# A change to a kernel

A Trainium2 kernel in Tile for eight cores. Each change is traced through the code before it is run; then its result is given, and at the end why.

## The inputs

From the reference program:

~~~python
D_MODEL = 1024
BATCH = 1
SEQ = 256
DEPTH = 1
CHUNK = 64
N_META = 16
POOL_WIDTH = 512
POOL_WINDOWS = (2, 4, 8, 16)
POOL_GROUPS = len(POOL_WINDOWS)
POOL_GROUP_DIM = POOL_WIDTH // POOL_GROUPS
POOL_OUT_DIM = D_MODEL // POOL_GROUPS
CONV_WIDTH = 512
CONV_KERNEL = 31
N_BRANCHES = 2
IN_COLS = POOL_WIDTH + 2 * CONV_WIDTH + N_BRANCHES * D_MODEL
N_EXPERTS = 32
TOP_K = 4
D_EXPERT = D_MODEL
SWIGLU_LIMIT = 7.0
SWIGLU_ALPHA = 1.702
MOE_BLOCK = 256
RMS_EPS = 1e-5
LN_EPS = 1e-5
kernel_name = "hybrid_pool_conformerconv_moe_block"
_drawn_inputs = setup_float32
def setup_float32(seed: int = 0) -> dict:
    key = jax.random.key(0)
    ks = jax.random.split(key, 24)
    f32 = jnp.float32
    n = lambda k, s, sc: jax.random.normal(k, s, f32) * sc
    L_ = DEPTH
    return {
        "x": n(ks[0], (BATCH, SEQ, D_MODEL), 1.0),
        "meta_tokens": n(ks[1], (N_META, D_MODEL), 1.0),
        "norm_mix_g": 1.0 + n(ks[2], (L_, D_MODEL), 0.05),
        "w_in": n(ks[3], (L_, D_MODEL, IN_COLS), D_MODEL ** -0.5),
        "b_in": n(ks[4], (L_, IN_COLS), 0.02),
        "w_pool_grp": n(ks[5], (L_, POOL_GROUPS, POOL_GROUP_DIM, POOL_OUT_DIM), POOL_GROUP_DIM ** -0.5),
        "pool_scale": 1.0 + n(ks[6], (L_, D_MODEL), 0.1),
        "w_dwconv": n(ks[7], (L_, CONV_KERNEL, CONV_WIDTH), CONV_KERNEL ** -0.5),
        "b_dwconv": n(ks[8], (L_, CONV_WIDTH), 0.02),
        "conv_ln_g": 1.0 + n(ks[9], (L_, CONV_WIDTH), 0.05),
        "conv_ln_b": n(ks[10], (L_, CONV_WIDTH), 0.02),
        "w_pw2": n(ks[11], (L_, CONV_WIDTH, D_MODEL), CONV_WIDTH ** -0.5),
        "b_pw2": n(ks[12], (L_, D_MODEL), 0.02),
        "w_out": n(ks[13], (L_, D_MODEL, D_MODEL), D_MODEL ** -0.5),
        "norm_ffn_g": 1.0 + n(ks[14], (L_, D_MODEL), 0.05),
        "router_w": n(ks[15], (L_, D_MODEL, N_EXPERTS), D_MODEL ** -0.5),
        "router_b": n(ks[16], (L_, N_EXPERTS), 0.01),
        "w_gate_up": n(ks[17], (L_, N_EXPERTS, D_MODEL, 2 * D_EXPERT), D_MODEL ** -0.5),
        "b_gate_up": n(ks[18], (L_, N_EXPERTS, 2 * D_EXPERT), 0.02),
        "w_down": n(ks[19], (L_, N_EXPERTS, D_EXPERT, D_MODEL), D_EXPERT ** -0.5),
        "b_down": n(ks[20], (L_, N_EXPERTS, D_MODEL), 0.02),
        "norm_final_g": 1.0 + n(ks[21], (D_MODEL,), 0.05),
    }
def setup_float32(seed=0):
    import zlib
    import numpy as np
    out = dict(_drawn_inputs(seed))
    spreads = {}
    factors = {'b_gate_up': 5.768, 'b_down': 6.568}
    for name, (base, spread) in spreads.items():
        noise = np.random.default_rng([zlib.crc32(name.encode()), seed]).standard_normal(out[name].shape)
        drawn = base * np.exp(spread * noise) if base else spread * noise
        out[name] = __import__('jax').numpy.asarray(drawn.astype(out[name].dtype))
    for name, factor in factors.items():
        out[name] = (out[name] * factor).astype(out[name].dtype)
    return out
def setup_inputs():
    return {k: jnp.asarray(v).astype(jnp.bfloat16) for k, v in setup_float32(0).items()}
~~~

## The kernel

This version passes the check below.

~~~python
import concourse.bass as bass
from concourse import mybir
BF = mybir.dt.bfloat16
F32 = mybir.dt.float32
HF = mybir.dt.float16
ALU = mybir.AluOpType
ACT = mybir.ActivationFunctionType
AX = mybir.AxisListType
C8 = ("core_a", "core_b", "hbm")
RG = [list(range(8))]
D = 1024
NM = 16
L = 272
NE = 4
CAP = 64
EPS = 1e-5
def input_shard_spec():
    return {
        "w_pool_grp": (None, ("core_a", "core_b"), None, "hbm"),
        "pool_scale": (None, C8),
        "w_dwconv": (None, None, C8),
        "b_dwconv": (None, C8),
        "w_pw2": (None, None, C8),
        "b_pw2": (None, C8),
        "w_out": (None, C8, None),
        "w_gate_up": (None, C8, None, None),
        "b_gate_up": (None, C8, None),
        "w_down": (None, C8, None, None),
        "b_down": (None, C8, None),
    }
def kernel(tc, ins, outs):
    nc = tc.nc
    out = outs[0]
    pid = nc.partition_id()
    def sync_dep(later, earlier, why):
        tc.add_manual_dep(
            later.ins, earlier.ins.name,
            mybir.DependencyInfo(mybir.DependencyClass.Sync, mybir.DependencyReason.DATA),
            reason=why)
    def after(later, earlier):
        tc.add_manual_dep(
            later.ins, earlier.ins.name,
            mybir.DependencyInfo(mybir.DependencyClass.NoSync, mybir.DependencyReason.DATA),
            reason="issue order")
    import contextlib
    with contextlib.ExitStack() as st:
        cst = st.enter_context(tc.tile_pool(name="cst", bufs=1))
        wp = st.enter_context(tc.tile_pool(name="wp", bufs=2))
        wpc = st.enter_context(tc.tile_pool(name="wpc", bufs=1))
        est = contextlib.ExitStack()
        sb = est.enter_context(tc.tile_pool(name="sb", bufs=1))
        c_all = cst.tile([128, 8, 128], HF, name="c_all")
        recv1 = cst.tile([128, 2048], HF, name="recv1")
        hn_all = cst.tile([128, 8, 256], HF, name="hn_all")
        g_all = cst.tile([128, 2, 32], F32, name="g_all")
        recv2 = cst.tile([128, 2048], HF, name="recv2")
        o_all = cst.tile([128, 8, 256], BF, name="o_all")
        ones = cst.tile([128, 128], BF, name="ones")
        nc.vector.memset(ones[:], 1.0)
        ident = cst.tile([128, 128], BF, name="ident")
        nc.gpsimd.affine_select(ident[:], ones[:], pattern=[[-1, 128]], base=0, channel_multiplier=1,
                                compare_op=ALU.is_equal, fill=0.0)
        identh = cst.tile([128, 128], HF, name="identh")
        nc.vector.tensor_copy(identh[:], ident[:])
        tri = cst.tile([128, 128], BF, name="tri")
        nc.gpsimd.affine_select(tri[:], ones[:], pattern=[[1, 128]], base=0, channel_multiplier=-1,
                                compare_op=ALU.is_gt, fill=0.0)
        iota1 = cst.tile([128, CAP], F32, name="iota1")
        nc.gpsimd.iota(iota1[:], pattern=[[1, CAP]], base=1, channel_multiplier=0,
                       allow_small_or_imprecise_dtypes=True)
        nhalf = cst.tile([128, 4], F32, name="nhalf")
        nc.vector.memset(nhalf[:], -0.5)
        eps1 = cst.tile([128, 1], F32, name="eps1")
        nc.vector.memset(eps1[:], EPS)
        warm = cst.tile([128, 4], F32, name="warm")
        nc.scalar.activation(warm[:], nhalf[:], ACT.Sigmoid)
        xt = [sb.tile([128, D], BF, name=f"x{i}") for i in range(2)]
        xm = sb.tile([NM, D], BF, name="xm")
        w_in = sb.tile([128, 8, 512], BF, name="w_in")
        wi = ins["w_in"][0].rearrange("(k p) n -> p k n", p=128)
        rows = sb.tile([64, 128], BF, name="rows")
        b5 = sb.tile([1, 512], BF, name="b5")
        grp = pid // 2
        nc.sync.dma_start(out=xt[0][:], in_=ins["x"][0, 0:128, :])
        nc.sync.dma_start(out=xt[1][:], in_=ins["x"][0, 128:256, :])
        nc.sync.dma_start(out=xm[:], in_=ins["meta_tokens"][:, :])
        nc.sync.dma_start(out=w_in[:, :, 128:192], in_=wi[:, :, bass.ds(512 + pid * 64, 64)])
        nc.sync.dma_start(out=w_in[:, :, 192:256], in_=wi[:, :, bass.ds(1024 + pid * 64, 64)])
        nc.sync.dma_start(out=w_in[:, :, 0:128], in_=wi[:, :, bass.ds(grp * 128, 128)])
        nc.sync.dma_start(out=w_in[:, :, 256:384], in_=wi[:, :, bass.ds(1536 + pid * 128, 128)])
        nc.sync.dma_start(out=w_in[:, :, 384:512], in_=wi[:, :, bass.ds(2560 + pid * 128, 128)])
        nc.vector.memset(rows[:], 0.0)
        nc.scalar.dma_start(out=rows[0:8, :], in_=ins["norm_mix_g"][0].rearrange("(r c) -> r c", c=128))
        nc.scalar.dma_start(out=rows[32:47, :], in_=ins["w_dwconv"][0, 0:30, :].rearrange("(r two) c -> r (two c)", two=2))
        nc.scalar.dma_start(out=rows[47:48, 0:64], in_=ins["w_dwconv"][0, 30:31, :])
        bi = ins["b_in"]
        nc.scalar.dma_start(out=b5[:, 128:256].rearrange("o (a c) -> o a c", a=2),
                            in_=bi[:, 512:1536].rearrange("o (a c) -> o a c", a=2)[:, :, bass.ds(pid * 64, 64)])
        nc.scalar.dma_start(out=b5[:, 0:128], in_=bi[:, bass.ds(grp * 128, 128)])
        nc.scalar.dma_start(out=b5[:, 256:512].rearrange("o (a c) -> o a c", a=2),
                            in_=bi[:, 1536:3584].rearrange("o (a c) -> o a c", a=2)[:, :, bass.ds(pid * 128, 128)])
        nc.gpsimd.dma_start(out=rows[16:17, :], in_=ins["pool_scale"][:, :])
        nc.gpsimd.dma_start(out=rows[17:18, :], in_=ins["b_pw2"][:, :])
        nc.gpsimd.dma_start(out=rows[8:16, :], in_=ins["norm_ffn_g"][0].rearrange("(r c) -> r c", c=128))
        bdw = sb.tile([1, 64], BF, name="bdw")
        nc.gpsimd.dma_start(out=bdw[:], in_=ins["b_dwconv"][:, :])
        w_pool = sb.tile([128, 128], BF, name="w_pool")
        nc.gpsimd.dma_start(out=w_pool[:], in_=ins["w_pool_grp"][0, 0])
        wgu = ins["w_gate_up"]
        wdn = ins["w_down"]
        gu_t, dn_t = [], []
        prev = []
        def load_gu(e, pool):
            g_l = []
            for k in range(8):
                t_ = pool.tile([128, 2048], BF, name=f"gu{k}", tag=f"gu{k}")
                g_l.append(t_)
                i_ = nc.sync.dma_start(out=t_[:], in_=wgu[0, e, k * 128:(k + 1) * 128, :])
                if len(prev) >= 3:
                    sync_dep(i_, prev[-3], "pace")
                prev.append(i_)
            gu_t.append(g_l)
        def load_dn(e, pool):
            d_l = []
            for k in range(4):
                t_ = pool.tile([128, 2048], BF, name=f"dn{k}", tag=f"dn{k}")
                if e < NE - 1:
                    src = wdn[0, e, k * 256:(k + 1) * 256, :].rearrange("(a p) n -> p a n", p=128)
                    t_ = t_[:].rearrange("p (a n) -> p a n", a=2)
                else:
                    src = wdn[0, e, :, k * 256:(k + 1) * 256].rearrange("(a p) n -> p a n", p=128)
                    t_ = t_[:].rearrange("p (a n) -> p a n", a=8)
                d_l.append(t_)
                for a in (slice(0, 4), slice(4, 8)) if (e, k) == (NE - 1, 3) else (slice(None),):
                    i_ = nc.sync.dma_start(out=t_[:, a], in_=src[:, a])
                    sync_dep(i_, prev[-3], "pace")
                    prev.append(i_)
            dn_t.append(d_l)
        for e in range(2):
            load_gu(e, wp)
            load_dn(e, wp)
        load_gu(2, wpc)
        sel = cst.tile([128, 2, 32], HF, name="sel")
        nc.vector.memset(sel[:], 0.0)
        for t in range(2):
            with nc.allow_low_precision("0/1 sums"):
                nc.vector.tensor_reduce(out=sel[:, t, t * 16:(t + 1) * 16],
                                        in_=ident[:].rearrange("p (r j) -> p j r", r=8), axis=AX.X, op=ALU.add)
        identf = cst.tile([128, 128], F32, name="identf")
        nc.vector.tensor_copy(identf[:], ident[:])
        m4 = cst.tile([128, 128], F32, name="m4")
        id32 = cst.tile([128, 32], F32, name="id32")
        nc.vector.tensor_reduce(out=id32[:], in_=ident[:].rearrange("p (q j) -> p j q", q=4), axis=AX.X, op=ALU.add)
        for q in range(4):
            nc.vector.tensor_copy(m4[:, q * 32:(q + 1) * 32], id32[:])
        ident2 = cst.tile([128, 64], BF, name="ident2")
        nc.vector.tensor_tensor(ident2[:], ident[:, 0:64], ident[:, 64:128], op=ALU.add)
        ptab = cst.tile([128, 8, 4], F32, name="ptab")
        nc.vector.memset(ptab[:], 0.0)
        for g, w in enumerate((2, 4, 8, 16)):
            nc.vector.memset(ptab[:, 2 * g:2 * g + 2, g:g + 1], 1.0 / w)
        pcoef = cst.tile([128, 4], F32, name="pcoef")
        nc.vector.tensor_copy(pcoef[:], ptab[:, bass.ds(pid, 1), :].rearrange("p a g -> p (a g)"))
        with tc.collective(replica_groups=RG, shared_outs=[c_all[:], recv1[:], hn_all[:], g_all[:], recv2[:], o_all[:]],
                           sems=7) as cc:
            s_c, s_r1, s_hn, s_g, s_f, s_f3, s_o = cc.sems
            with tc.psum_pool(name="psA", bufs=8) as pp:
                def bank(dt=F32):
                    n = 512 if dt == F32 else 1024
                    return pp.tile([128, n], dt, name="bank", tag="bank")
                pr_ps = bank(BF)
                nc.tensor.transpose(pr_ps[:, 0:64], rows[:], ident[0:64, 0:64])
                cols = cst.tile([128, 64], F32, name="cols")
                nc.vector.tensor_copy(cols[:], pr_ps[:, 0:64])
                g_mix = lambda k: cols[:, k:k + 1]
                g_ffn = lambda k: cols[:, 8 + k:9 + k]
                onel = sb.tile([1, L], BF, name="onel")
                nc.vector.memset(onel[:], 1.0)
                ss = sb.tile([128, 3], F32, name="ss")
                nc.vector.memset(ss[:], 1.0)
                junk = sb.tile([128, D], BF, name="junk", tag="tA0")
                junk2 = sb.tile([128, D], BF, name="junk2", tag="tA1")
                nc.scalar.activation(junk[:], xt[0][:], ACT.Square, accum_out=ss[:, 0:1])
                nc.vector.scalar_tensor_tensor(out=junk2[:], in0=xt[1][:], scalar=1.0, in1=xt[1][:], op0=ALU.mult,
                                               op1=ALU.mult, accum_out=ss[:, 1:2])
                junk3 = sb.tile([NM, D], BF, name="junk3", tag="tC")
                nc.scalar.activation(junk3[:], xm[:], ACT.Square, accum_out=ss[0:NM, 2:3])
                rs = sb.tile([128, 3], F32, name="rs")
                nc.vector.tensor_scalar(rs[:], ss[:], 1.0 / D, EPS, op0=ALU.mult, op1=ALU.add)
                pow_i = nc.gpsimd.tensor_tensor(rs[:], rs[:], nhalf[:, 0:3], op=ALU.pow)
                wdiag = sb.tile([128, 16, 64], BF, name="wdiag")
                wd_i = nc.gpsimd.tensor_tensor(
                    wdiag[:], ident2[:].unsqueeze(1).to_broadcast([128, 16, 64]),
                    cols[:, 32:48].unsqueeze(2).to_broadcast([128, 16, 64]), op=ALU.mult)
                after(wd_i, pow_i)
                def pool_dma(**kw):
                    after(nc.gpsimd.dma_start(**kw), wd_i)
                w_pw2 = sb.tile([128, 4, 128], BF, name="w_pw2")
                pool_dma(out=w_pw2[:], in_=ins["w_pw2"][0].rearrange("(p k) n -> p k n", k=4))
                lnp = sb.tile([128, 8], BF, name="lnp")
                pool_dma(out=lnp[:, 0:4], in_=ins["conv_ln_g"][0].rearrange("(p k) -> p k", k=4))
                pool_dma(out=lnp[:, 4:8], in_=ins["conv_ln_b"][0].rearrange("(p k) -> p k", k=4))
                lnf = sb.tile([128, 8], F32, name="lnf")
                nc.gpsimd.tensor_copy(lnf[:], lnp[:])
                w_out = sb.tile([128, D], BF, name="w_out")
                pool_dma(out=w_out[:], in_=ins["w_out"][0])
                xown = sb.tile([32, D], BF, name="xown")
                xv = ins["x"][0].rearrange("(t q) d -> t q d", t=2)
                pool_dma(out=xown[:], in_=xv[:, bass.ds(pid * 16, 16), :])
                rw = sb.tile([128, 8, 32], BF, name="rw")
                pool_dma(out=rw[:], in_=ins["router_w"][0].rearrange("(p k) n -> p k n", k=8))
                gfr = sb.tile([128, 8], BF, name="gfr")
                pool_dma(out=gfr[:], in_=ins["norm_ffn_g"][0].rearrange("(p k) -> p k", k=8))
                rb = sb.tile([1, 32], BF, name="rb")
                pool_dma(out=rb[:], in_=ins["router_b"][:, :])
                bgu = cst.tile([9, NE, 2, 128], BF, name="bgu")
                for gi in range(2):
                    nc.vector.memset(bgu[:, :, gi, :], float(gi))
                pool_dma(out=bgu[0:8], in_=ins["b_gate_up"][0].rearrange("e (g m p) -> m e g p", g=2, p=128))
                bdn = cst.tile([NE, D], BF, name="bdn")
                pool_dma(out=bdn[:], in_=ins["b_down"][0])
                gfin = sb.tile([4, 256], BF, name="gfin")
                pool_dma(out=gfin[:], in_=ins["norm_final_g"].rearrange("(q f) -> q f", q=4))
                e8 = cst.tile([9, 8, 64], BF, name="e8")
                nc.vector.memset(e8[:], 1.0)
                nc_e8 = nc.gpsimd.affine_select(e8[0:8], e8[0:8], pattern=[[-1, 8], [0, 64]], base=0,
                                                channel_multiplier=1, compare_op=ALU.is_equal, fill=0.0)
                q4 = cst.tile([4, 4, 32], BF, name="q4")
                nc_q4 = nc.gpsimd.affine_select(q4[:], ones[0:4, :].rearrange("a (b c) -> a b c", b=4), pattern=[[-1, 4], [0, 32]], base=0,
                                        channel_multiplier=1, compare_op=ALU.is_equal, fill=0.0)
                after(nc_e8, wd_i)
                after(nc_q4, wd_i)
                xs = [sb.tile([128, D], HF, name=f"xs{i}", tag=f"tA{i}") for i in range(2)]
                xsm = sb.tile([NM, D], HF, name="xsm", tag="tC")
                nc.vector.tensor_scalar(xs[0][:], xt[0][:], rs[:, 0:1], None, op0=ALU.mult)
                nc.vector.tensor_scalar(xsm[:], xm[:], rs[0:NM, 2:3], None, op0=ALU.mult)
                nc.vector.tensor_scalar(xs[1][:], xt[1][:], rs[:, 1:2], None, op0=ALU.mult)
                xT = sb.tile([128, 8, L], HF, name="xT", tag="tD")
                for k in range(8):
                    tp = bank(HF)
                    ks = slice(k * 128, (k + 1) * 128)
                    nc.tensor.transpose(tp[:, 0:NM], xsm[:, ks], identh[0:NM, 0:NM])
                    nc.tensor.transpose(tp[:, NM:NM + 128], xs[0][:, ks], identh[:])
                    nc.tensor.transpose(tp[:, NM + 128:L], xs[1][:, ks], identh[:])
                    if k % 2:
                        nc.scalar.activation(xT[:, k, :], tp[:, 0:L], ACT.Copy, scale=g_mix(k))
                    else:
                        nc.vector.tensor_scalar(xT[:, k, :], tp[:, 0:L], g_mix(k), None, op0=ALU.mult)
                def proj(c0, t0):
                    ps = bank()
                    nc.tensor.matmul(ps[:, 0:L - t0], b5[:, c0:c0 + 128], onel[:, t0:L], start=True, stop=False)
                    for k in range(8):
                        nc.tensor.matmul(ps[:, 0:L - t0], w_in[:, k, c0:c0 + 128], xT[:, k, t0:L],
                                         start=False, stop=k == 7)
                    return ps
                ps_vg = proj(128, 0)
                a2 = sb.tile([128, 288], HF, name="a2")
                nc.vector.memset(a2[:], 0.0)
                sg = sb.tile([128, L], F32, name="sg", tag="sg")
                nc.scalar.activation(sg[0:64, :], ps_vg[64:128, 0:L], ACT.Sigmoid)
                nc.vector.tensor_tensor(a2[0:64, 14:14 + L], ps_vg[0:64, 0:L], sg[0:64, :], op=ALU.mult)
                nc.scalar.copy(a2[64:128, 13:13 + L], a2[0:64, 14:14 + L])
                ps_u = proj(0, 0)
                c_ps = bank()
                for t in range(2):
                    o_ = c_ps[:, t * 64:(t + 1) * 64]
                    nc.tensor.matmul(o_, ones[0:1, :], bdw[:], start=True, stop=False)
                    for pr in range(16):
                        k0 = 2 * pr + t * 128
                        nc.tensor.matmul(o_, a2[:, k0:k0 + 128], wdiag[:, pr, :], start=False, stop=pr == 15)
                c_sb = sb.tile([128, 128], HF, name="c_sb")
                nc.vector.tensor_copy(c_sb[:], c_ps[:, 0:128])
                inc = cc.remote_dma_broadcast_einops(c_all[:], c_sb[:], remote_sem=s_c, repeat="R p f -> S p R f")
                cc.wait_inc(s_c, inc, acquire=[c_all[:]])
                rw32 = sb.tile([128, 8, 32], F32, name="rw32")
                nc.gpsimd.tensor_copy(rw32[:], rw[:])
                ps_ga = proj(256, NM)
                ps_gb = proj(384, NM)
                sga = sb.tile([128, 256], F32, name="sga")
                sgb = sb.tile([128, 256], F32, name="sgb")
                nc.scalar.activation(sga[:], ps_ga[:, 0:256], ACT.Sigmoid)
                nc.scalar.activation(sgb[:], ps_gb[:, 0:256], ACT.Sigmoid)
                u = sb.tile([128, L], F32, name="u", tag="u")
                nc.vector.tensor_copy(u[:], ps_u[:, 0:L])
                win = [u]
                for i, w in enumerate((1, 2, 4, 8)):
                    s_ = sb.tile([128, L], F32, name=f"win{i}", tag="win", bufs=3)
                    lo = 2 * w - 1
                    nc.vector.tensor_tensor(s_[:, lo:L], win[-1][:, lo:L], win[-1][:, lo - w:L - w], op=ALU.add)
                    win.append(s_)
                dacc = u
                for g in range(4):
                    n_ = sb.tile([128, 256], HF if g == 3 else F32, name=f"dacc{g}", tag="dacc", bufs=2)
                    nc.vector.scalar_tensor_tensor(out=n_[:], in0=win[g + 1][:, NM:L], scalar=pcoef[:, g:g + 1],
                                                   in1=u[:, NM:L] if g == 0 else dacc[:], op0=ALU.mult,
                                                   op1=ALU.subtract if g == 0 else ALU.add)
                    dacc = n_
                ya_ps = bank()
                nc.tensor.matmul(ya_ps[:, 0:256], w_pool[:], dacc[:], start=True, stop=True)
                m1 = sb.tile([128, 256], F32, name="m1")
                nc.vector.scalar_tensor_tensor(out=m1[:], in0=ya_ps[:, 0:256], scalar=cols[:, 16:17], in1=sga[:],
                                               op0=ALU.mult, op1=ALU.mult)
                st6 = sb.tile([128, 2, 6], F32, name="st6")
                mv = sb.tile([128, 2, 2], F32, name="mv")
                cn = sb.tile([128, 2, 512], HF, name="cn", tag="tA0")
                lrs = sb.tile([128, 2], F32, name="lrs")
                cview = c_all[:].rearrange("p r (t c) -> p t r c", t=2)
                ccop = sb.tile([128, 2, 512], HF, name="ccop", tag="tA1")
                for t in range(2):
                    nc.vector.tensor_copy(ccop[:, t, :].rearrange("p (r c) -> p r c", r=8), cview[:, t])
                    nc.vector.bn_stats(st6[:, t, :], ccop[:, t, :])
                    nc.vector.bn_aggr(mv[:, t, :], st6[:, t, :])
                nc.vector.tensor_scalar(lrs[:], mv[:, :, 1], EPS, None, op0=ALU.add)
                nc.gpsimd.tensor_tensor(lrs[:], lrs[:], nhalf[:, 0:2], op=ALU.pow)
                for t in range(2):
                    nc.vector.tensor_scalar(cn[:, t, :], ccop[:, t, :], mv[:, t, 0:1], lrs[:, t:t + 1],
                                            op0=ALU.subtract, op1=ALU.mult)
                sl = sb.tile([128, 4, 256], HF, name="sl", tag="tC")
                yb_ps = bank()
                for k in range(4):
                    tp = bank(HF)
                    for t in range(2):
                        nc.tensor.transpose(tp[:, t * 128:(t + 1) * 128], cn[:, t, :].rearrange("p (c k) -> p k c", k=4)[:, k, :], identh[:])
                    nc.scalar.activation(sl[:, k, :], tp[:, 0:256], ACT.Silu, scale=lnf[:, k:k + 1], bias=lnf[:, 4 + k:5 + k])
                    nc.tensor.matmul(yb_ps[:, 0:256], w_pw2[:, k, :], sl[:, k, :], start=k == 0, stop=k == 3)
                m2 = sb.tile([128, 256], F32, name="m2", tag="sg")
                nc.vector.scalar_tensor_tensor(out=m2[:], in0=yb_ps[:, 0:256], scalar=cols[:, 17:18], in1=sgb[:],
                                               op0=ALU.add, op1=ALU.mult)
                mixed = sb.tile([128, 256], HF, name="mixed")
                nc.vector.tensor_tensor(mixed[:], m1[:], m2[:], op=ALU.add)
                part1 = sb.tile([128, 2048], HF, name="part1", tag="tD")
                for t in range(2):
                    for h in range(2):
                        ps = bank()
                        nc.tensor.matmul(ps[:], mixed[:, t * 128:(t + 1) * 128], w_out[:, h * 512:(h + 1) * 512],
                                         start=True, stop=True)
                        o_ = part1[:, t * 1024 + h * 512:t * 1024 + (h + 1) * 512]
                        if h:
                            nc.scalar.copy(o_, ps[:])
                        else:
                            nc.vector.tensor_copy(o_, ps[:])
                inc = cc.remote_dma_broadcast_einops(recv1[:], part1[:], remote_sem=s_r1,
                                                     rearrange="R (S j) f -> S (R j) f")
                cc.wait_inc(s_r1, inc, acquire=[recv1[:]])
                gf_ps = bank()
                nc.tensor.matmul(gf_ps[:, 0:256], q4[:].rearrange("a b c -> a (b c)"), gfin[:], start=True, stop=True)
                gfb = cst.tile([128, 256], F32, name="gfb")
                nc.scalar.copy(gfb[:], gf_ps[:, 0:256])
                rb_ps = bank()
                nc.tensor.matmul(rb_ps[0:32, 0:32], ones[0:1, 0:32], rb[:], start=True, stop=True)
                rbb = sb.tile([32, 32], F32, name="rbb")
                nc.vector.tensor_copy(rbb[:], rb_ps[0:32, 0:32])
                hq_ps = bank()
                hT_ps = bank()
                for q in range(4):
                    nc.tensor.matmul(hq_ps[q * 32:(q + 1) * 32, 0:256], ident[0:32, 0:32], xown[:, q * 256:(q + 1) * 256],
                                     start=True, stop=False, tile_position=(0, q * 32), skip_group_check=True)
                for k in range(8):
                    nc.tensor.matmul(hT_ps[:, k * 32:(k + 1) * 32], xown[:].rearrange("r (c k) -> r k c", k=8)[:, k, :], ident[0:32, 0:32],
                                     start=k == 0, stop=False, skip_group_check=True)
                for t in range(2):
                    for q in range(4):
                        nc.tensor.matmul(hq_ps[q * 32:(q + 1) * 32, 0:256], sel[:, t, :],
                                         recv1[:, t * 1024 + q * 256:t * 1024 + (q + 1) * 256],
                                         start=False, stop=t == 1, tile_position=(0, q * 32), skip_group_check=True)
                for t in range(2):
                    for k in range(8):
                        nc.tensor.matmul(hT_ps[:, k * 32:(k + 1) * 32],
                                         recv1[:, t * 1024:(t + 1) * 1024].rearrange("r (c k) -> r k c", k=8)[:, k, :],
                                         sel[:, t, :],
                                         start=False, stop=t == 1, skip_group_check=True)
                hq = cst.tile([128, 256], F32, name="hq")
                nc.vector.tensor_copy(hq[:], hq_ps[:, 0:256])
                ssq = sb.tile([128, 1], F32, name="ssq")
                hjunk = sb.tile([128, 256], BF, name="hjunk")
                nc.scalar.activation(hjunk[:], hq_ps[:, 0:256], ACT.Square, accum_out=ssq[:])
                hgT = sb.tile([128, 8, 32], F32, name="hgT", tag="u")
                nc.vector.tensor_tensor(hgT[:], hT_ps[:, 0:256].rearrange("p (k t) -> p k t", k=8),
                                        gfr[:].unsqueeze(2).to_broadcast([128, 8, 32]), op=ALU.mult)
                sm_ps = bank()
                nc.tensor.matmul(sm_ps[:, 0:1], m4[:], ssq[:], start=True, stop=True)
                hrs = sb.tile([128, 1], F32, name="hrs")
                nc.vector.tensor_scalar(hrs[:], sm_ps[:, 0:1], 1.0 / D, EPS, op0=ALU.mult, op1=ALU.add)
                nc.gpsimd.tensor_tensor(hrs[:], hrs[:], nhalf[:, 0:1], op=ALU.pow)
                hnq = sb.tile([128, 256], HF, name="hnq")
                nc.vector.tensor_scalar(hnq[:], hq[:], hrs[:], None, op0=ALU.mult)
                inc = cc.remote_dma_broadcast_einops(hn_all[:], hnq[:], remote_sem=s_hn,
                                                     repeat="R (i j) f -> S (R j) i f", sizes={"j": 16})
                cc.wait_inc(s_hn, inc, acquire=[hn_all[:]])
                lg_ps = bank()
                for k in range(8):
                    nc.tensor.matmul(lg_ps[0:32, 0:32], hgT[:, k, :], rw32[:, k, :], start=k == 0, stop=k == 7)
                lg = sb.tile([32, 32], F32, name="lg")
                nc.vector.scalar_tensor_tensor(out=lg[:], in0=lg_ps[0:32, 0:32], scalar=hrs[0:32, :], in1=rbb[:],
                                               op0=ALU.mult, op1=ALU.add)
                m8 = sb.tile([32, 8], F32, name="m8")
                nc.vector.max(out=m8[:], in_=lg[:])
                nm = sb.tile([32, 1], F32, name="nm")
                nc.vector.tensor_scalar(nm[:], m8[:, 0:1], -1.0, None, op0=ALU.mult)
                ex = sb.tile([32, 32], F32, name="ex")
                nc.scalar.activation(ex[:], lg[:], ACT.Exp, bias=nm[:])
                exm = sb.tile([32, 32], F32, name="exm")
                es = sb.tile([32, 1], F32, name="es")
                nc.vector.scalar_tensor_tensor(out=exm[:], in0=lg[:], scalar=m8[:, 3:4], in1=ex[:], op0=ALU.is_ge,
                                               op1=ALU.mult, accum_out=es[:])
                nc.vector.reciprocal(es[:], es[:])
                gt = sb.tile([32, 32], F32, name="gt")
                nc.vector.tensor_scalar(gt[:], exm[:], es[:], None, op0=ALU.mult)
                inc = cc.remote_dma_broadcast_einops(g_all[:], gt[:], remote_sem=s_g,
                                                     repeat="R (t j) e -> S (R j) t e", sizes={"j": 16})
                cc.wait_inc(s_g, inc, acquire=[g_all[:]])
            est.close()
            wp3 = st.enter_context(tc.tile_pool(name="wp3", bufs=1, reuse_waits="tile"))
            lt = st.enter_context(tc.tile_pool(name="lt", bufs=1, reuse_waits="tile"))
            load_dn(2, wp3)
            load_gu(3, wp)
            load_dn(3, wp)
            with tc.psum_pool(name="acc", bufs=1) as pacc, tc.psum_pool(name="pf", bufs=1) as pf, \
                    tc.psum_pool(name="psB", bufs=3) as pp:
                def bank(dt=F32):
                    n = 512 if dt == F32 else 1024
                    return pp.tile([128, n], dt, name="bankB", tag="bankB")
                g4 = lt.tile([128, 2, 4], F32, name="g4")
                nc.vector.tensor_copy(g4[:], g_all[:, :, bass.ds(pid * 4, 4)])
                g4b = lt.tile([128, 2, 4], BF, name="g4b")
                nc.vector.tensor_copy(g4b[:], g4[:])
                mk = lt.tile([128, 2, 4], BF, name="mk")
                nc.vector.tensor_scalar(mk[:], g4[:], 0.0, None, op0=ALU.is_gt)
                rk_ps = bank()
                nc.tensor.matmul(rk_ps[:, 0:4], tri[:], mk[:, 0, :], start=True, stop=True)
                nc.tensor.matmul(rk_ps[:, 4:8], tri[:], mk[:, 1, :], start=True, stop=False)
                nc.tensor.matmul(rk_ps[:, 4:8], ones[:], mk[:, 0, :], start=False, stop=True)
                pos = lt.tile([128, 8], F32, name="pos")
                nc.vector.scalar_tensor_tensor(out=pos[:], in0=rk_ps[:, 0:8], scalar=1.0,
                                               in1=mk[:].rearrange("p t e -> p (t e)"), op0=ALU.add, op1=ALU.mult)
                def dispatch(p):
                    pp_ = pos
                    if p:
                        pp_ = lt.tile([128, 8], F32, name="posp")
                        nc.vector.tensor_scalar(pp_[:], pos[:], float(-CAP * p), None, op0=ALU.add)
                    S = lt.tile([128, 8, CAP], HF, name="S")
                    nc.vector.tensor_tensor(S[:], iota1[:].unsqueeze(1).to_broadcast([128, 8, CAP]),
                                            pp_[:].unsqueeze(2).to_broadcast([128, 8, CAP]), op=ALU.is_equal)
                    xg = lt.tile([128, 8, NE * CAP], HF, name="xg")
                    for k in range(8):
                        ps = bank()
                        for t in range(2):
                            q, f = (k // 2), (k % 2) * 128
                            nc.tensor.matmul(ps[:, 0:256], hn_all[:, q * 2 + t, f:f + 128],
                                             S[:, t * 4:(t + 1) * 4, :].rearrange("p e s -> p (e s)"),
                                             start=t == 0, stop=t == 1)
                        if k % 2:
                            nc.scalar.activation(xg[:, k, :], ps[:, 0:256], ACT.Copy, scale=g_ffn(k))
                        else:
                            nc.vector.tensor_scalar(xg[:, k, :], ps[:, 0:256], g_ffn(k), None, op0=ALU.mult)
                    sgT = lt.tile([128, NE, 2, 128], HF, name="sgTp" if p else "sgT")
                    for t in range(2):
                        Sg = lt.tile([128, NE, 2, CAP], HF, name=f"Sg{t}")
                        nc.gpsimd.tensor_tensor(Sg[:, :, 0, :], S[:, t * 4:(t + 1) * 4, :],
                                                g4b[:, t, :].unsqueeze(2).to_broadcast([128, NE, CAP]), op=ALU.mult)
                        nc.gpsimd.tensor_copy(Sg[:, :, 1, :], Sg[:, :, 0, :])
                        ps = bank(HF)
                        for e in range(NE):
                            nc.tensor.transpose(ps[:, e * 128:(e + 1) * 128], Sg[:, e].rearrange("p a s -> p (a s)"),
                                                identh[:])
                        nc.vector.tensor_copy(sgT[:, :, t, :], ps[:, 0:512].rearrange("p (e n) -> p e n", e=NE))
                    return xg, sgT
                xg0, sgT0 = dispatch(0)
                for t in range(2):
                    nc.tensor.matmul(rk_ps[0:1, 8:12], ones[:, 0:1], mk[:, t, :], start=t == 0, stop=t == 1)
                cmax = lt.tile([1, 1], F32, name="cmax")
                nc.vector.tensor_reduce(out=cmax[:], in_=rk_ps[0:1, 8:12], axis=AX.X, op=ALU.max)
                cnt_i = lt.tile([1, 1], mybir.dt.int32, name="cnt_i")
                nc.vector.tensor_copy(cnt_i[:], cmax[:])
                ET = mybir.EngineType
                cnt = nc.values_load(cnt_i[0:1, 0:1], engines=(ET.PE, ET.Activation, ET.DVE, ET.Pool), min_val=0,
                                     max_val=256)
                g4T = lt.tile([4, 2, 128], BF, name="g4T")
                ps = bank(BF)
                for t in range(2):
                    nc.tensor.transpose(ps[0:4, t * 128:(t + 1) * 128], g4b[:, t, :], ident[:])
                nc.vector.tensor_copy(g4T[:].rearrange("p t n -> p (t n)"), ps[0:4, 0:256])
                acc = [[pacc.tile([128, 512], F32, name=f"acc{t}{h}") for h in range(2)] for t in range(2)]
                for t in range(2):
                    for h in range(2):
                        nc.tensor.matmul(acc[t][h][:], g4T[:, t, :], bdn[:].rearrange("e (q h f) -> e q h f", h=2, f=128)[:, :, h, :], start=True, stop=False,
                                         skip_group_check=True)
                def gate_up(e, xg, gw, sfx=""):
                    pg, pu = bank(), bank()
                    for gi, ps in ((0, pg), (1, pu)):
                        nc.tensor.matmul(ps[:], bgu[:, e, gi, :], e8[:].rearrange("a b c -> a (b c)"), start=True,
                                         stop=False, skip_group_check=True)
                    for k in range(8):
                        if k == 4:
                            yield
                        for gi, ps in ((0, pg), (1, pu)):
                            for m in range(8):
                                c0 = gi * 1024 + m * 128
                                nc.tensor.matmul(ps[:, m * CAP:(m + 1) * CAP], gw[k][:, c0:c0 + 128],
                                                 xg[:, k, e * CAP:(e + 1) * CAP],
                                                 start=False, stop=k == 7, skip_group_check=True)
                    ga = lt.tile([128, 512], HF, name="ga", bufs=2)
                    nc.vector.tensor_scalar(ga[:], pg[:], 7.0, None, op0=ALU.min)
                    sg_ = lt.tile([128, 512], HF, name="sgm", bufs=2)
                    sig_i = nc.scalar.activation(sg_[:], ga[:], ACT.Sigmoid, scale=1.702)
                    if e == NE - 1 and not sfx:
                        after(nc.scalar.activation(warm[:], ones[:, 0:4], ACT.Sqrt), sig_i)
                    up = lt.tile([128, 512], HF, name="up", bufs=2)
                    nc.vector.tensor_scalar(up[:], pu[:], 8.0, -6.0, op0=ALU.min, op1=ALU.max)
                    gs = lt.tile([128, 512], HF, name="gs", bufs=2)
                    nc.vector.tensor_tensor(gs[:], up[:], ga[:], op=ALU.mult)
                    av = lt.tile([128, 8, CAP], HF, name="av" + sfx, bufs=1 if sfx else 2)
                    nc.vector.tensor_tensor(av[:].rearrange("p m s -> p (m s)"), gs[:], sg_[:], op=ALU.mult)
                    yield av
                def down(av, dw):
                    py = bank()
                    for k in range(8):
                        for h in range(2):
                            nc.tensor.matmul(py[h * 64:(h + 1) * 64, :], av[:, k, :],
                                             dw[k // 2][:, k % 2, :].rearrange("p (q h f) -> p q h f", h=2,
                                                                                               f=128)[:, :, h, :],
                                             start=k == 0, stop=k == 7, tile_position=(0, h * 64), skip_group_check=True)
                    ysb = lt.tile([128, 512], HF, name="ysb", bufs=2)
                    nc.scalar.copy(ysb[:], py[:])
                    return ysb
                def combine(e, sgT, ysb):
                    for t in range(2):
                        for h in range(2):
                            nc.tensor.matmul(acc[t][h][:], sgT[h * 64:(h + 1) * 64, e, t, :],
                                             ysb[h * 64:(h + 1) * 64, :], start=False, stop=False,
                                             tile_position=(h * 64, 0), skip_group_check=True)
                def down_q(c, av):
                    py = bank()
                    for k in range(8):
                        for h in range(2):
                            nc.tensor.matmul(py[h * 64:(h + 1) * 64, 0:128], av[:, k, :],
                                             dn_t[NE - 1][c][:, k, h * 128:(h + 1) * 128], start=k == 0, stop=k == 7,
                                             tile_position=(0, h * 64), skip_group_check=True)
                    yq = lt.tile([128, 128], HF, name="yq", bufs=2)
                    if c % 2:
                        nc.vector.tensor_copy(yq[:], py[:, 0:128])
                    else:
                        nc.scalar.copy(yq[:], py[:, 0:128])
                    return yq
                def combine_q(c, yq):
                    for t in range(2):
                        for h in range(2):
                            nc.tensor.matmul(acc[t][h][:, c * 128:(c + 1) * 128], sgT0[h * 64:(h + 1) * 64, NE - 1, t, :],
                                             yq[h * 64:(h + 1) * 64, :], start=False, stop=True,
                                             tile_position=(h * 64, 0), skip_group_check=True)
                def overflow(p):
                    with tc.If(cnt > CAP * p):
                        xg, sgT = dispatch(p)
                        for e in range(NE):
                            gw, dw = [], []
                            for k in range(8):
                                gw.append(wpc.tile([128, 2048], BF, name=f"gu{k}", tag=f"gu{k}"))
                                nc.gpsimd.dma_start(out=gw[k][:], in_=wgu[0, e, k * 128:(k + 1) * 128, :])
                            for k in range(4):
                                dw.append(wp3.tile([128, 2048], BF, name=f"dn{k}", tag=f"dn{k}")[:].rearrange(
                                    "p (a n) -> p a n", a=2))
                                nc.gpsimd.dma_start(out=dw[k], in_=wdn[0, e, k * 256:(k + 1) * 256, :].rearrange(
                                    "(a p) n -> p a n", p=128))
                            av = [v for v in gate_up(e, xg, gw, "o")][-1]
                            combine(e, sgT, down(av, dw))
                        if p < 3:
                            overflow(p + 1)
                f_ps = pf.tile([128, 512], F32, name="f_ps")
                part2 = lt.tile([128, 4, 2, 256], HF, name="part2")
                ssf = lt.tile([128, 1], F32, name="ssf")
                fjunk = lt.tile([128, 256], BF, name="fjunk")
                def sum_q(qs):
                    for q in qs:
                        for t in range(2):
                            nc.tensor.matmul(f_ps[q * 32:(q + 1) * 32, 0:256], sel[:, t, :],
                                             recv2[:, q * 512 + t * 256:q * 512 + (t + 1) * 256],
                                             start=False, stop=t == 1, tile_position=(0, q * 32), skip_group_check=True)
                    ps_ = slice(qs[0] * 32, (qs[-1] + 1) * 32)
                    nc.scalar.activation(fjunk[ps_, :], f_ps[ps_, 0:256], ACT.Square, accum_out=ssf[ps_, :])
                with tc.manual_schedule(engines={mybir.EngineType.PE}):
                    nc.tensor.matmul(f_ps[:, 0:256], identf[:], hq[:], start=True, stop=False, skip_group_check=True)
                    g = [gate_up(e, xg0, gu_t[e]) for e in range(NE)]
                    run = lambda e: [v for v in g[e]][-1]
                    av0 = run(0)
                    av1 = run(1)
                    y0 = down(av0, dn_t[0])
                    av2 = run(2)
                    combine(0, sgT0, y0)
                    y1 = down(av1, dn_t[1])
                    next(g[3])
                    combine(1, sgT0, y1)
                    y2 = down(av2, dn_t[2])
                    av3 = next(g[3])
                    combine(2, sgT0, y2)
                    overflow(1)
                    yq = [None] * 4
                    for c in range(3):
                        yq[c] = down_q(c, av3)
                        if c:
                            combine_q(c - 1, yq[c - 1])
                    combine_q(2, yq[2])
                    for t in range(2):
                        for h, cp in ((0, nc.vector.tensor_copy), (1, nc.scalar.copy)):
                            cp(part2[:, 0:3, t, h * 128:(h + 1) * 128], acc[t][h][:, 0:384].rearrange("p (q f) -> p q f", q=3))
                    inc = cc.remote_dma_broadcast_einops(
                        recv2[:, 0:1536], part2[:, 0:3].rearrange("p q t f -> p (q t f)"), remote_sem=s_f,
                        rearrange="R (S j) f -> S (R j) f")
                    yq[3] = down_q(3, av3)
                    combine_q(3, yq[3])
                    for t in range(2):
                        for h, cp in ((0, nc.vector.tensor_copy), (1, nc.scalar.copy)):
                            cp(part2[:, 3, t, h * 128:(h + 1) * 128], acc[t][h][:, 384:512])
                    inc3 = cc.remote_dma_broadcast_einops(
                        recv2[:, 1536:2048], part2[:, 3].rearrange("p t f -> p (t f)"), remote_sem=s_f3,
                        rearrange="R (S j) f -> S (R j) f")
                    cc.wait_inc(s_f, inc, acquire=[recv2[:, 0:1536]])
                    sum_q([0, 1, 2])
                    cc.wait_inc(s_f3, inc3, acquire=[recv2[:, 1536:2048]])
                    sum_q([3])
                    sm2 = bank()
                    nc.tensor.matmul(sm2[:, 0:1], m4[:], ssf[:], start=True, stop=True)
                std = lt.tile([128, 1], F32, name="std")
                nc.scalar.activation(std[:], sm2[:, 0:1], ACT.Sqrt, scale=1.0 / D, bias=eps1[:])
                nc.vector.reciprocal(std[:], std[:])
                oq = lt.tile([128, 256], BF, name="oq")
                nc.vector.scalar_tensor_tensor(out=oq[:], in0=f_ps[:, 0:256], scalar=std[:], in1=gfb[:], op0=ALU.mult,
                                               op1=ALU.mult)
                inc = cc.remote_dma_broadcast_einops(o_all[:], oq[:], remote_sem=s_o,
                                                     repeat="R (i j) f -> S (R j) i f", sizes={"j": 16})
                cc.wait_inc(s_o, inc, acquire=[o_all[:]])
        ov = out[0].rearrange("(t p) (q f) -> p t q f", t=2, q=4)
        oa = o_all[:].rearrange("p (q t) f -> p t q f", t=2)
        nc.sync.dma_start(out=ov[:, 0], in_=oa[:, 0])
        nc.scalar.dma_start(out=ov[:, 1], in_=oa[:, 1])
~~~

## The check

Each version is built for the chip and then run in the instruction-level simulator with its race detector on. The run must end, and the outputs must be finite and agree with the reference within bounds. A version can fail by a data race, a semaphore race, a deadlock, NaN or inf, wrong values, a read of memory that it has not written, or a refusal by the build. The simulator fills memory that was never written with NaN and refuses most reads of bytes that still belong to an earlier tile. Tile gives a tile its slot at its first write; tiles of one tag take their slots in the order in which the code first writes them, while other ready work may be reordered; a deadlock over slots is found when the kernel is built.

## Change 1, to the kernel above

~~~diff
--- before.py
+++ after.py
@@ -433,14 +433,10 @@
                 pos = lt.tile([128, 8], F32, name="pos")
                 nc.vector.scalar_tensor_tensor(out=pos[:], in0=rk_ps[:, 0:8], scalar=1.0,
                                                in1=mk[:].rearrange("p t e -> p (t e)"), op0=ALU.add, op1=ALU.mult)
-                def dispatch(p):
-                    pp_ = pos
-                    if p:
-                        pp_ = lt.tile([128, 8], F32, name="posp")
-                        nc.vector.tensor_scalar(pp_[:], pos[:], float(-CAP * p), None, op0=ALU.add)
+                def dispatch(more):
                     S = lt.tile([128, 8, CAP], HF, name="S")
                     nc.vector.tensor_tensor(S[:], iota1[:].unsqueeze(1).to_broadcast([128, 8, CAP]),
-                                            pp_[:].unsqueeze(2).to_broadcast([128, 8, CAP]), op=ALU.is_equal)
+                                            pos[:].unsqueeze(2).to_broadcast([128, 8, CAP]), op=ALU.is_equal)
                     xg = lt.tile([128, 8, NE * CAP], HF, name="xg")
                     for k in range(8):
                         ps = bank()
@@ -453,7 +449,7 @@
                             nc.scalar.activation(xg[:, k, :], ps[:, 0:256], ACT.Copy, scale=g_ffn(k))
                         else:
                             nc.vector.tensor_scalar(xg[:, k, :], ps[:, 0:256], g_ffn(k), None, op0=ALU.mult)
-                    sgT = lt.tile([128, NE, 2, 128], HF, name="sgTp" if p else "sgT")
+                    sgT = lt.tile([128, NE, 2, 128], HF, name="sgTo" if more else "sgT")
                     for t in range(2):
                         Sg = lt.tile([128, NE, 2, CAP], HF, name=f"Sg{t}")
                         nc.gpsimd.tensor_tensor(Sg[:, :, 0, :], S[:, t * 4:(t + 1) * 4, :],
@@ -465,7 +461,7 @@
                                                 identh[:])
                         nc.vector.tensor_copy(sgT[:, :, t, :], ps[:, 0:512].rearrange("p (e n) -> p e n", e=NE))
                     return xg, sgT
-                xg0, sgT0 = dispatch(0)
+                xg0, sgT0 = dispatch(False)
                 for t in range(2):
                     nc.tensor.matmul(rk_ps[0:1, 8:12], ones[:, 0:1], mk[:, t, :], start=t == 0, stop=t == 1)
                 cmax = lt.tile([1, 1], F32, name="cmax")
@@ -473,8 +469,7 @@
                 cnt_i = lt.tile([1, 1], mybir.dt.int32, name="cnt_i")
                 nc.vector.tensor_copy(cnt_i[:], cmax[:])
                 ET = mybir.EngineType
-                cnt = nc.values_load(cnt_i[0:1, 0:1], engines=(ET.PE, ET.Activation, ET.DVE, ET.Pool), min_val=0,
-                                     max_val=256)
+                cnt = nc.values_load(cnt_i[0:1, 0:1], min_val=0, max_val=256)
                 g4T = lt.tile([4, 2, 128], BF, name="g4T")
                 ps = bank(BF)
                 for t in range(2):
@@ -548,23 +543,21 @@
                             nc.tensor.matmul(acc[t][h][:, c * 128:(c + 1) * 128], sgT0[h * 64:(h + 1) * 64, NE - 1, t, :],
                                              yq[h * 64:(h + 1) * 64, :], start=False, stop=True,
                                              tile_position=(h * 64, 0), skip_group_check=True)
-                def overflow(p):
-                    with tc.If(cnt > CAP * p):
-                        xg, sgT = dispatch(p)
+                fgu = [wp.tile([128, 2048], BF, name=f"gu{k}", tag=f"gu{k}") for k in range(8)]
+                fdn = [wp.tile([128, 2048], BF, name=f"dn{k}", tag=f"dn{k}")[:].rearrange("p (a n) -> p a n", a=2)
+                       for k in range(4)]
+                def overflow():
+                    with tc.If(cnt > CAP), tc.For_i(CAP, cnt, CAP):
+                        nc.vector.tensor_scalar(pos[:], pos[:], -float(CAP), None, op0=ALU.add)
+                        xg, sgT = dispatch(True)
                         for e in range(NE):
-                            gw, dw = [], []
                             for k in range(8):
-                                gw.append(wpc.tile([128, 2048], BF, name=f"gu{k}", tag=f"gu{k}"))
-                                nc.gpsimd.dma_start(out=gw[k][:], in_=wgu[0, e, k * 128:(k + 1) * 128, :])
+                                nc.gpsimd.dma_start(out=fgu[k][:], in_=wgu[0, e, k * 128:(k + 1) * 128, :])
                             for k in range(4):
-                                dw.append(wp3.tile([128, 2048], BF, name=f"dn{k}", tag=f"dn{k}")[:].rearrange(
-                                    "p (a n) -> p a n", a=2))
-                                nc.gpsimd.dma_start(out=dw[k], in_=wdn[0, e, k * 256:(k + 1) * 256, :].rearrange(
+                                nc.gpsimd.dma_start(out=fdn[k], in_=wdn[0, e, k * 256:(k + 1) * 256, :].rearrange(
                                     "(a p) n -> p a n", p=128))
-                            av = [v for v in gate_up(e, xg, gw, "o")][-1]
-                            combine(e, sgT, down(av, dw))
-                        if p < 3:
-                            overflow(p + 1)
+                            av = [v for v in gate_up(e, xg, fgu, "o")][-1]
+                            combine(e, sgT, down(av, fdn))
                 f_ps = pf.tile([128, 512], F32, name="f_ps")
                 part2 = lt.tile([128, 4, 2, 256], HF, name="part2")
                 ssf = lt.tile([128, 1], F32, name="ssf")
@@ -587,12 +580,12 @@
                     av2 = run(2)
                     combine(0, sgT0, y0)
                     y1 = down(av1, dn_t[1])
+                    combine(1, sgT0, y1)
+                    overflow()
                     next(g[3])
-                    combine(1, sgT0, y1)
                     y2 = down(av2, dn_t[2])
                     av3 = next(g[3])
                     combine(2, sgT0, y2)
-                    overflow(1)
                     yq = [None] * 4
                     for c in range(3):
                         yq[c] = down_q(c, av3)
~~~

### Trace

**Step 1. The hunks in order.**
- `dispatch(p)` becomes `dispatch(more)`. The `posp` tile goes, and the `is_equal` that fills `S` reads `pos` directly.
- The second `sgT` is named `sgTo` instead of `sgTp`, with the same shape [128, 4, 2, 128] HF.
- `xg0, sgT0 = dispatch(False)` replaces `dispatch(0)`.
- `values_load` loses its `engines` list.
- `overflow` allocates no weights from `wpc` or `wp3`. Twelve tiles `fgu`, `fdn` come from `wp` under tags `gu0..7`, `dn0..3`. The nested `If` becomes one `tc.If(cnt > CAP)` around `tc.For_i(CAP, cnt, CAP)`, with `pos` decremented in place.
- In the PE schedule, `combine(1)` moves before `next(g[3])`. `overflow()` moves from after `combine(2)` to just before `next(g[3])`.

**Step 2. `pos` changed in place.** `dispatch(False)` reads `pos` holding ranks 1..256, or 0 where the token is not routed. On trip 1 the loop subtracts 64, so ranks 65..128 become 1..64 and match `iota1`. Trip 2 subtracts 64 again, so ranks 129..192 become 1..64. On trip 3, ranks 193..256 match. Unrouted entries go to -64, -128 and -192, which never match 1..64. Ranks already served are at most 0. Nothing outside `dispatch` reads `pos` after `xg0` is built, so the values are right.

**Step 3. Trip counts.** With cnt = 64 the `If` is false. With cnt = 65 the loop starts at 64 and runs once. With cnt = 129 it takes 64 and 128, two trips. With cnt = 256 it takes 64, 128 and 192, three trips. These equal the old p = 1, 2, 3 tests `cnt > 64`, `> 128`, `> 192`. The count closes.

**Step 4. `values_load` without an engine list.** This loop's back edge is an all-engine barrier, and SP also needs the bound. Without the list, the load is presumably issued for every engine, but the builder's default is not printed. SP's loads are written before the loop and wait on pacing and on slots freed by expert 0 or by the closed pool. No fault follows from the printed lines.

**Step 5. Slots of `wp`: can `fgu` and `fdn` get one?** The tags have `bufs=2`. First writes in code order for `gu0` are expert 0 (slot 0), expert 1 (slot 1), expert 3 (slot 0, after expert 0) and `fgu[0]` (slot 1, after expert 1). Expert 1's last gate-up reader is in `run(1)` and its last `dn` reader is in `y1 = down(av1, dn_t[1])`. Both stand before `overflow()` in the PE order. Expert 2's `gu` tiles are in `wpc` and its `dn` tiles in `wp3`, so `y2` after the loop still has its weights. The weight slots close, and `bufs=2` is enough.

**Step 6. Weights rewritten inside the loop.** For e = 0..3, `nc.gpsimd.dma_start(out=fgu[k][:], ...)` overwrites what the previous e's matmuls read. Tile tracks WAR on the tile itself and inserts the waits, and the back edge is a full barrier between trips. Each `fgu` and `fdn` byte is written before `gate_up` and `down` read it: eight tiles of 2048 columns, and four of 2x1024. This closes.

**Step 7. PSUM.** `bankB` has three buffers. Before the loop, `y1`'s `py` has been copied to `ysb`, and `g[3]` has not started because its body runs only at the first `next`. No `pg`/`pu` pair is open across the loop. The matmuls into `acc` inside the loop use `start=False`, after the opening bias matmul with `start=True`. That is sound accumulation as the Trainium skill's PSUM page describes `first_mm`. The banks close.

**Step 8. `lt` tiles that the loop's bodies allocate.** Each must get a slot while older tiles of its tag are still wanted.
- `S`, `Sg0`, `Sg1`: readers of the first set lie inside `dispatch(False)`, which is complete before the loop. These close.
- `sgTo`: its own tag, so `sgT0` survives for `combine(2)` and `combine_q`.
- `avo`: its own tag, so `av2` survives for `down(av2, dn_t[2])`.
- `ga`, `sgm`, `up`, `gs`, `ysb`: two buffers each. Earlier users are consumed by expert 2's `run` and by `combine(0)`, `combine(1)`. These close.
- `xg`: `xg = lt.tile([128, 8, NE * CAP], HF, name="xg")`, in a pool with `bufs=1`. It has the same name and therefore the same tag in both calls, with no `more` in the name.

**Step 9. When does `xg0` end?** `xg0` is the first tile of tag `xg`. Its readers come from `g = [gate_up(e, xg0, gu_t[e]) for e in range(NE)]`. `run(0)`, `run(1)` and `run(2)` are traced before the loop. Expert 3's matmuls read `xg[:, k, 192:256]` of `xg0`. They are traced at `next(g[3])` for k = 0..3 and at `av3 = next(g[3])` for k = 4..7, both now after `overflow()`. In the kernel before the change, both stood before `overflow(1)`, so `xg0` was finished when `dispatch(1)` wrote a new `xg`.

**Step 10. Following the slot.** In the loop, the second `xg` is first written by `nc.vector.tensor_scalar(xg[:, 0, :], ...)`. It needs the single `xg` slot, which is freed by `xg0`'s release. That release depends on every accessor, expert 3's 128 gate-up matmuls included. Those run on PE under `manual_schedule(engines={PE})`, which holds PE to code order. They stand behind the loop, whose own PE work reads the new `xg`. The loop also schedules as a unit with nothing from outside interleaved. So the write waits for the release, the release waits for expert 3's matmuls, and those wait for the loop. That is a cycle.

**Step 11. Can anything break the cycle?** Could a false `cnt > CAP` hide it? No: slots are assigned when the kernel is scheduled, and the `If` body is scheduled whatever the runtime count. Could the matmuls move ahead? The manual PE order forbids it. Could `reuse_waits="tile"` on `lt` give a second buffer? The printed `bufs=1` gives one. Nothing breaks it.

**Step 12. Space.** `sgTo` replaces `sgTp` at equal size, `posp` is gone, and the `wp` tags keep their sizes. There is no growth.

**Step 13. Weighing.** The cycle on tag `xg` holds on every schedule and would be met at build, before any simulated value exists. A builder objection to the loop's bounds is possible, but no printed line supports one. The forecast is a slot deadlock between the loop's `xg` and expert 3's reads of `xg0`.

Verdict before the run: it deadlocks (chance of passing: 5 in 100).

### Result

The version deadlocked.

~~~text
concourse.bass_interp.DeadlockException: Deadlock detected!
Tile xg_1264 (needed by I-1248, BassTileConditionalBlock from kernel.py::550) is waiting for a slot of tag 'xg' (without tag= or offset=, a tile's tag is its name) of pool 'lt' (bufs=1); all of that tag's slots are held by xg_672.
If the tiles on a line above must be live at the same time, raise bufs= for their tag or give some of them another tag.
Core 0, ins I-2026, InstMatmult from kernel.py::486 deadlocked waiting for instruction I-1248, BassTileConditionalBlock from kernel.py::550 to start in instruction I-2026
Core 0, ins I-2026, InstMatmult from kernel.py::486 deadlocked waiting for instruction I-2002, InstMatmult from kernel.py::514 to start in instruction I-2026
Core 0, ins I-2027, InstMatmult from kernel.py::486 deadlocked waiting for instruction I-2026, InstMatmult from kernel.py::486 to start in instruction I-2027
Core 0, ins I-2028, InstMatmult from kernel.py::494 deadlocked waiting for instruction I-2027, InstMatmult from kernel.py::486 to start in instruction I-2028
Core 0, ins I-2028, InstMatmult from kernel.py::494 deadlocked waiting for instruction I-2026, InstMatmult from kernel.py::486 to start in instruction I-2028
Core 0, ins I-2028, InstMatmult from kernel.py::494 deadlocked waiting for instruction I-2002, InstMatmult from kernel.py::514 to start in instruction I-2028
Core 0, ins I-2029, InstMatmult from kernel.py::494 deadlocked waiting for instruction I-2002, InstMatmult from kernel.py::514 to start in instruction I-2029
Core 0, ins I-2029, InstMatmult from kernel.py::494 deadlocked waiting for instruction I-2028, InstMatmult from kernel.py::494 to start in instruction I-2029
Core 0, ins I-2030, InstMatmult from kernel.py::494 deadlocked waiting for instruction I-2002, InstMatmult from /op
~~~

## Trying a fix

Steps 9 and 10 found this fault: xg_1264, needed by the block I-1248, waits for the one slot of tag 'xg' held by xg_672, and the waiting I-2026 is a gate-up matmul. The fault is where `overflow()` was moved; after `combine(2, sgT0, y2)` every `xg0` reader precedes the block, without another 4096 bytes per partition.

~~~diff
--- before.py
+++ after.py
@@ -582,9 +582,9 @@
                     y1 = down(av1, dn_t[1])
                     combine(1, sgT0, y1)
-                    overflow()
                     next(g[3])
                     y2 = down(av2, dn_t[2])
                     av3 = next(g[3])
                     combine(2, sgT0, y2)
+                    overflow()
                     yq = [None] * 4
                     for c in range(3):
~~~

Both halves of expert 3's gate-up now precede the loop, so `xg0` can be released before the block writes its `xg`. `fgu` and `fdn` still follow expert 1 in `wp`; `avo` and `sgTo` keep `av3` and `sgT0` intact, and no `bankB` tile is open across the loop. No tile is added, so space does not grow. The remaining risk is the runtime-bounded loop itself, whose back edge and semaphores the deadlock kept from being tested. Chance of passing: 80 in 100.

The patched version passed the check.

The run confirms that the slot cycle is gone with the loop, its in-place `pos` and the `wp` weights kept; the patched version was not run on a chip. It does not show how many trips the inputs cause. The patch cures the fault but gives up the earlier place of `overflow()`, ahead of `next(g[3])` and `y2`. The other place to mend, untested here, is the name of `xg`, varied by `more` as `sgTo` is.

## Why change 1 failed

The deciding rule, from the message and Tile's slot allocation, is that a slot is freed only after every accessor of its tile has finished. With one buffer, every reader of the older tile must be able to run before the first write of the newer one. In the original kernel the shared name was harmless, because `av3 = next(g[3])` stood before `overflow(1)`.

On a chip. The build stops while the instructions are being ordered, so no program exists and nothing reaches a chip.

The trace in hindsight. The forecast before the run of the change was right. Steps 8 to 11 decided it, and they hold: the shared name `xg`, the late readers of `xg0`, and the closed cycle.

Recounted: 8 × 2 × 8 = 128 matmuls, columns 192 to 256 for expert 3, and one, two and three trips for cnt 65, 129 and 256.

Step 4 rested on a guess, `presumably issued for every engine`. The patched version keeps that `values_load` and the loop, so step 13's doubt about the loop's bounds is settled for the check.

To carry over. When a block that allocates a tile from a one-buffer tag is moved earlier, list every later reader of the tag's previous tile. If one of those readers must run after the block, as on an engine that is held to code order and has work in the block, the slot can never be freed for the block.
